# A change to a kernel

A Trainium2 kernel in raw Bass. Each change is traced through the code before it is run; then its result is given, and at the end why.

## The inputs

From the reference program:

~~~python
D_MODEL = 1024
BATCH = 1
SEQ = 256
DEPTH = 2
CHUNK = 64
MIX_WIDTH = D_MODEL
N_MIXERS = 4
GROUP_WIDTH = MIX_WIDTH // N_MIXERS
POOL_WINDOWS = (2, 4, 8, 16)
POOL_GROUP = GROUP_WIDTH // len(POOL_WINDOWS)
SGU_HEADS = 4
SGU_BLOCK = 128
SGU_HEAD_DIM = GROUP_WIDTH // SGU_HEADS
LRU_BLOCKS = 4
LRU_BLOCK_DIM = GROUP_WIDTH // LRU_BLOCKS
CONV_WIDTH = 4
LRU_C = 8.0
HGRN_HEADS = 4
HGRN_HEAD_DIM = GROUP_WIDTH // HGRN_HEADS
N_IN_SLICES = 9
IN_WIDTH = N_IN_SLICES * GROUP_WIDTH
D_FF = 7 * D_MODEL // 2
N_EXPERTS = 8
TOP_K = 2
N_DENSE = (DEPTH + 1) // 2
N_MOE = DEPTH // 2
EPS = 1e-6
MIN_FORGET = 1e-30
kernel_name = 'hybrid_stream_block'
~~~

The reference program's inputs, by name, type and shape:

~~~text
x: float32 [1, 256, 1024]
c: float32 [1, 1024]
w_mod: float32 [2, 1024, 6144]
b_mod: float32 [2, 6144]
norm_mix: float32 [2, 1024]
norm_ffn: float32 [2, 1024]
norm_final: float32 [1024]
w_in: float32 [2, 1024, 2304]
w_out: float32 [2, 1024, 1024]
pool_w: float32 [2, 4, 64, 64]
pool_scale: float32 [2, 256]
pool_out_norm: float32 [2, 256]
sgu_ws: float32 [2, 4, 128, 128]
sgu_b: float32 [2, 4, 128]
sgu_out_norm: float32 [2, 256]
conv_w: float32 [2, 4, 256]
conv_b: float32 [2, 256]
lru_wa: float32 [2, 4, 64, 64]
lru_ba: float32 [2, 256]
lru_wx: float32 [2, 4, 64, 64]
lru_bx: float32 [2, 256]
lru_lambda: float32 [2, 256]
lru_out_norm: float32 [2, 256]
hgrn_gamma: float32 [2, 256]
hgrn_out_norm: float32 [2, 256]
ffn_w1: float32 [1, 1024, 3584]
ffn_w3: float32 [1, 1024, 3584]
ffn_w2: float32 [1, 3584, 1024]
router_w: float32 [1, 1024, 8]
router_b: float32 [1, 8]
moe_w1: float32 [1, 8, 1024, 3584]
moe_w3: float32 [1, 8, 1024, 3584]
moe_w2: float32 [1, 8, 3584, 1024]
~~~

## The kernel

This version passes the check below. Parts that the changes do not touch are left out, as marked.

~~~python
from contextlib import ExitStack
import concourse.bass as bass
from concourse import mybir
P = 128
D = 1024
KB = D // P
T = 256
TT = T // P
DEPTH = 2
G = 256
CB = G // P
HD = 64
NH = G // HD
WINDOWS = (2, 4, 8, 16)
CONV = 4
LRU_C = 8.0
DFF = 7 * D // 2
W = 512
NJ = DFF // W
HB = W // P
NE = 8
SLOTS = P
EPS = 1e-6
MIN_FORGET = 1e-30
C = 16
NC = T // C
CT_ = P // C
RING = 6
EDGE = P + 16
LN_FLOOR = 2.0 ** -60
F32 = mybir.dt.float32
F32R = mybir.dt.float32r
I32 = mybir.dt.int32
ALU = mybir.AluOpType
ACT = mybir.ActivationFunctionType
X = mybir.AxisListType.X
ROWS = {}
_at = 0
for _name, _n in (("norm_mix", KB), ("norm_ffn", KB), ("pool_scale", CB), ("pool_out", CB), ("sgu_out", CB),
                  ("conv_w", CONV * CB), ("conv_b", CB), ("lru_ba", CB), ("lru_bx", CB), ("lambda", CB),
                  ("lru_out", CB), ("hgrn_out", CB), ("gamma", DEPTH * CB),
                  ("b_sh1", KB), ("b_sc1", KB), ("b_sh2", KB), ("b_sc2", KB)):
    ROWS[_name] = (_at, _n)
    _at += _n
NROWS = _at
COLS = {n: i * G for i, n in enumerate(("pa", "pu", "pv", "px", "pg", "dq", "dfz", "di", "dg"))}
GROUPS = ("dfz", "di", "dq", "px", "pg", "pv", "dg", "pu", "pa")
WIN_ORDER = (3, 2, 1, 4, 0)
MOD_PARTS = ("sh1", "sc1", "sh2", "sc2", "g1", "g2")
MOD_COL = {"sh1": 0, "sc1": 1, "g1": 2, "sh2": 3, "sc2": 4, "g2": 5}
FFN_ORDER = ([("w1", 0), ("w3", 0)]
             + [x for j in range(1, NJ) for x in (("w1", j), ("w3", j), ("w2", j - 1))] + [("w2", NJ - 1)])
NCH = len(FFN_ORDER)
GATHER = 4
UNITS = 2 * NCH
HIGHS = 3
assert UNITS % HIGHS == 0
QUARTERS = [u for j in range(NJ + 1) for u in
            ([(w, j, 2 * i + hb) for i in range(2) for w in ("w1", "w3") for hb in range(2)] if j < NJ else [])
            + ([("w2", j - 1, hb) for hb in range(HB)] if j else [])]
QUARTER = {u: m for m, u in enumerate(QUARTERS)}
PAIR = 2
assert PAIR * NCH % RING == 0 and NE % PAIR == 0
GROUPS_OF = [(0, 1), (2, 3), (4, 5), (6,)]
WIDE = 2 * W
def _ups(J):
    halves = range(2) if len(GROUPS_OF[J]) == 2 else range(1)
    return [(w, J, h) for w in ("w1", "w3") for h in halves]
MOE_ORDER = []
for _J in range(len(GROUPS_OF)):
    MOE_ORDER += _ups(_J)
    if _J:
# ... lines 73 to 78 stand in the diff
class Steps:
    def __init__(self, sem, names):
        self.sem, self.names = sem, names
        self.count = 0
        self.index = {n: i + 1 for i, n in enumerate(names)}
    def at(self, name, rep=0):
        return rep * len(self.names) + self.index[name]
    def said(self, name):
        assert self.names[self.count % len(self.names)] == name, (self.names[self.count % len(self.names)], name)
        self.count += 1
N_ROW_LOADS = 17
STORES = 3
FIRST_CONSTS = 10
DVE_K = 6
MIX_CONSTS = 22
N_CONSTS = 81
CHAIN = CB * (NC - 1)
STEPS = {
    "pre_v":
        ("params neg abs min gm gd0 gd1 gs gr p0 p1 c1 lb0 lb1 lbo lbn ls lk0 lk1").split(),
    "pre_a":
        ("c gexp lexp lln").split(),
    "pre_t":
        ("c rows").split(),
    "mod_v":
        ("c0k0 c0k1 c0k2 c0k3 c0k4 c0k5 c0k6 c0k7 c1k0 c1k1 c1k2 c1k3 c1k4 c1k5 c1k6 c1k7").split(),
    "first_v":
        ("c0k0 c0k1 c0k2 c0k3 c0k4 c0k5 c1k0 c1k1 c1k2 c1k3 c1k4 c1k5").split(),
    "mod_t":
        ("sum").split(),
    "mod_e":
        ("add fin").split(),
    "gate_t":
        ("sum").split(),
    "gate_v":
        ("g0 g1").split(),
    "norm_v":
        ("rc0 xn0 rc1 xn1 h2 h3 h6 h7").split(),
    "norm_a":
        ("sq0 rt0 sq1 rt1 h0 h1 h4 h5").split(),
    "norm_t":
        ("t0 t1 t2 t3").split(),
    "mix_v":
        ("wst f0 f1 k0 k1 fa fb kc lf b0 b1 bk kd v vx0 vx1 vx2 vx3 vx4 vx5 vx6 vx7 cv00 cv01 cv02 xc0 "
         "cv10 cv11 cv12 xc1 qt a2 m m0 ix bb hs0 hs1 yc_raw sf0 sf1 mu vc0 vc1 rvr vn0 vn1 yb_raw rec_d "
         "od yd0 yd1 rec_c yc0 yc1 rec_b yb0 yb1 rec_a ya0 ya1").split(),
    "mix_a":
        ("sig lna lnb lnk eb ea kh q kt xp gate_c gv0 gv1 r0 r1 i0 i1 a0 a1 th0 th1 sm gate_d sqc sv0 sv1 "
         "rv gu pa sqd rtd rtc pd sqb rtb ps0 ps1 sqa rta").split(),
    "mix_t":
        ("dfz ws di dq kt px u0 u1 u2 u3 u4 u5 u6 u7 pg pv wa wx sc0 dg pu pa sc1 o z ssd ssc aband ssb "
         "apool ssa wout0 wout1 wout2 wout3").split(),
    "tri_d":
        ("d").split(),
    "tri_e":
        ("e").split(),
    "tri_q":
        ("q").split(),
    "chain_v":
        ("s").split(),
    "res_v":
        ("r0 r1 r2 r3 r4 r5 r6 r7").split(),
    "ffn_v":
        ("a0 a1").split(),
    "ffn_a":
        ("s0 s1").split(),
    "part_a":
        ("h0 h1 a0 a1 a2 a3 a4 a5 a6").split(),
    "part_v":
        ("h0 h1 a0 a1 a2 a3 a4 a5 a6").split(),
    "ffn_h":
        ("q").split(),
    "ffn_l":
        ("q").split(),
    "ffn_u":
        ("q").split(),
    "route_v":
        ("lgt lg max0 eq0 cand0 first0 pick0 lg2 max1 eq1 cand1 first1 pick1 sel diff ch1 ch0 one w1 w2 sw1 sw2 wt ch2 "
         "most most_i idle").split(),
    "route_a":
# ... lines 159 to 196 left out
def hybrid_stream_block(nc, a, out):
    ctx = ExitStack()
    with ctx:
# ... lines 200 to 211 left out
        xn = sb("xn", [P, TT, D])
        y_t = xn[:, :, :].rearrange("p t (b c) -> p (t b) c", c=T)
# ... lines 214 to 217 left out
        ident, ones, head_ones, triu, lower, before, iota_f = (consts[:, i, :] for i in range(7))
# ... lines 219 to 278 left out
        bank = [ctx.enter_context(nc.psum_tensor(f"bank{i}", [P, W], F32)) for i in range(8)]
# ... lines 280 to 298 left out
        gate_t, gate_v = steps("gate_t"), steps("gate_v")
# ... lines 300 to 366 left out
        number = {key: n for n, (key, _, _) in enumerate(chunks)}
# ... lines 368 to 416 left out
        def _(eng):
            for n, (key, src, _) in enumerate(chunks):
# ... lines 419 to 467 left out
        def _(eng):
# ... lines 469 to 488 left out
            made(eng.affine_select(out=ident, in_=ident, compare_op=ALU.is_equal, fill=0.0, base=0,
# ... lines 490 to 526 left out
            for g, win in enumerate(WINDOWS):
# ... lines 528 to 531 left out
                for m, n in ((band_a[:, g, :], EDGE), (band_b[:, g, :], P)):
# ... lines 533 to 536 left out
                    made(eng.tensor_tensor(m[:, 0:P], m[:, 0:P], ident, ALU.subtract))
# ... lines 538 to 553 left out
        def _(eng):
            mm = nc.tensor.matmul
            def row_sum_columns(l, part):
# ... lines 557 to 565 left out
                for k in range(KB):
                    ins = mm(b[:, n * KB + k:n * KB + k + 1], mod_acc[:, n % 2, k * P:(k + 1) * P], ones[:, 0:1],
                             start=not more, stop=True, skip_group_check=more)
                mark(ins.then_inc(mod_t.sem, 1), mod_t, "sum")
            def first_columns(n, half):
                key = ("mod", 0, MOD_PARTS[n], half)
                arrived(eng, key)
                for k in range(DVE_K, KB):
                    for i in range(KB // 2):
                        c = n * KB + half * KB // 2 + i
                        mm(mod_bank(0, n)[:, c:c + 1], wide(key)[:, k, i * P:(i + 1) * P], c_act[:, k:k + 1],
                           start=half == 0 and k == DVE_K and i == 0, stop=False, skip_group_check=True)
            def row_sum_wide(l, which, b):
# ... lines 579 to 581 left out
                for half in range(2):
                    ins = mm(b[half][:, :], ones, mod_acc[:, n % 2, half * W:(half + 1) * W], start=True, stop=True)
                mark(ins.then_inc(gate_t.sem, 1), gate_t, "sum")
            def turn_xn(q):
                for tt in range(TT):
                    eng.wait_ge(norm_v.sem, norm_v.at(f"xn{tt}", q))
                    for b in range(4):
                        for i in range(2):
                            ins = nc.tensor.transpose(bank[4 + b][:, i * T + tt * P:i * T + (tt + 1) * P],
                                                      xn[:, tt, (2 * b + i) * P:(2 * b + i + 1) * P], ident)
# ... lines 592 to 596 left out
            def mixers(l):
                free = {"px": (mix_a, "sig"), "pg": (mix_v, "v"), "pv": (mix_a, "q"), "dg": (mix_a, "xp"),
                        "pu": (mix_a, "gate_c"), "pa": (mix_a, "gv1")}
                def project(name):
# ... lines 601 to 607 left out
                    for i in range(2):
                        for k in range(KB):
                            if name == "dfz" and i == 0 and k % 2 == 0:
                                h_made(2 * l, k)
                            if name in ("di", "pv", "pa"):
                                ins = mm(b[:, i * G:(i + 1) * G], h_t[:, k, i * P:(i + 1) * P], w[:, k, off:off + G],
                                         start=k == 0, stop=k == KB - 1)
                            else:
                                ins = mm(b[:, i * T:(i + 1) * T], w[:, k, off + i * P:off + (i + 1) * P], h_t[:, k, :],
                                         start=k == 0, stop=k == KB - 1)
                    mark(ins.then_inc(mix_t.sem, 1), mix_t, name)
                def channel_sum(b, src, name):
                    for i in range(CB):
                        ins = mm(b[:, 0:T], ones, src[:, i * T:(i + 1) * T], start=i == 0, stop=i == CB - 1)
# ... lines 622 to 624 left out
                for h in range(NH):
                    ins = nc.tensor.transpose(bank[3][:, h * P:(h + 1) * P], ws_t[:, h, :], ident)
# ... lines 627 to 630 left out
                for tt in range(TT):
                    for i in range(CB):
                        ins = nc.tensor.transpose(bank[4][:, tt * G + i * P:tt * G + (i + 1) * P],
                                                  tmp[:, 4, i * T + tt * P:i * T + (tt + 1) * P], ident)
# ... lines 635 to 637 left out
                for n, (i, tt, q) in enumerate((i, tt, q) for i in range(CB) for tt in range(TT) for q in range(2)):
# ... lines 639 to 641 left out
                    ins = mm(b[q * HD:(q + 1) * HD, :], tmp[:, 5, tt * G + h * HD:tt * G + (h + 1) * HD],
# ... lines 643 to 649 left out
                for k, name in ((1, "wa"), (2, "wx")):
                    for i in range(CB):
                        ins = mm(bank[3 + k][:, i * T:(i + 1) * T], blocks[:, k, i, :], tmp[:, 7, i * T:(i + 1) * T],
                                 start=True, stop=True)
                    mark(ins.then_inc(mix_t.sem, 1), mix_t, name)
                def scores(i):
                    for r in range(C):
                        eng.wait_ge(tri_q.sem, tri_q.at("q", (l * CB + i) * C + r))
                        for tt in range(TT):
                            c0 = (tt * CB + i) * 2 * C
                            ins = mm(bank[6][:, c0 + r:c0 + 2 * C:C],
# ... lines 661 to 671 left out
                for tt in range(TT):
                    eng.wait_ge(mix_v.sem, mix_v.at(f"sf{tt}", l))
                    for h in range(NH):
                        q, i = h % 2, h // 2
                        mm(bank[3][q * HD:(q + 1) * HD, i * T + tt * P:i * T + (tt + 1) * P],
# ... lines 677 to 679 left out
                for h in range(NH):
                    q, i = h % 2, h // 2
                    for c in range(1, NC):
                        ins = mm(bank[3][q * HD:(q + 1) * HD, i * T + c * C:i * T + (c + 1) * C],
# ... lines 684 to 690 left out
                for tt in range(TT):
                    for i in range(CB):
                        mm(bank[4][:, i * T + tt * P:i * T + (tt + 1) * P], row_sel[:, i, :], sgu_bias[:, :],
                           start=tt == 0 and i == 0, stop=False, skip_group_check=True)
                for tt in range(TT):
                    for h in range(NH):
                        q, i = h % 2, h // 2
                        ins = mm(bank[4][q * HD:(q + 1) * HD, i * T + tt * P:i * T + (tt + 1) * P],
# ... lines 699 to 707 left out
                mark(mm(bank[7][:, :], head_ones, tmp[:, 2, :], start=True, stop=True).then_inc(mix_t.sem, 1),
# ... lines 709 to 711 left out
                channel_sum(bank[5], tmp[:, 8, :], "ssc")
                eng.wait_ge(mix_a.sem, mix_a.at("pa", l))
                eng.wait_ge(mix_v.sem, mix_v.at("sf1", l))
                eng.wait_ge(s_const, N_CONSTS)
                for g in range(NH):
                    q, i = g % 2, g // 2
                    mm(bank[6][q * HD:(q + 1) * HD, i * T:i * T + EDGE], tmp[:, 11, g * HD:(g + 1) * HD],
                       band_a[:, g, :], start=i == 0, stop=False, skip_group_check=True)
                    ins = mm(bank[6][q * HD:(q + 1) * HD, i * T + P:(i + 1) * T],
                             tmp[:, 11, G + g * HD:G + (g + 1) * HD], band_b[:, g, :],
                             start=False, stop=True, skip_group_check=True)
                mark(ins.then_inc(mix_t.sem, 1), mix_t, "aband")
                eng.wait_ge(mix_a.sem, mix_a.at("sqb", l))
                eng.wait_ge(mix_a.sem, mix_a.at("rtd", l))
                channel_sum(bank[7], tmp[:, 4, :], "ssb")
                eng.wait_ge(mix_a.sem, mix_a.at("pd", l))
                eng.wait_ge(mix_v.sem, mix_v.at("yb_raw", l))
                for i in range(CB):
                    ins = mm(bank[4][:, i * T:(i + 1) * T], blocks[:, 0, i, :], tmp[:, 6, i * T:(i + 1) * T],
                             start=True, stop=True)
                mark(ins.then_inc(mix_t.sem, 1), mix_t, "apool")
                eng.wait_ge(mix_a.sem, mix_a.at("rtb", l))
                row_sum_wide(l, 0, (bank[6], bank[7]))
                eng.wait_ge(mix_a.sem, mix_a.at("sqa", l))
                eng.wait_ge(mix_a.sem, mix_a.at("rtc", l))
                channel_sum(bank[5], tmp[:, 1, :], "ssa")
                for half in range(2):
                    arrived(eng, ("wout", l, half))
                for name in ("gate_d", "gu", "pa"):
                    eng.wait_ge(mix_a.sem, mix_a.at(name, l))
                eng.wait_ge(mix_v.sem, mix_v.at("od", l))
                for n, (name, g) in enumerate((("yc1", 2), ("yd1", 3), ("yb1", 1), ("ya1", 0))):
                    eng.wait_ge(mix_v.sem, mix_v.at(name, l))
                    for tt in range(TT):
                        for half in range(2):
                            for i in range(2 * g, 2 * g + 2):
                                ins = mm(bank[2 * tt + half][:, :], y_t[:, i, tt * P:(tt + 1) * P],
                                         wide(("wout", l, half))[:, i, :], start=n == 0 and i == 2 * g,
                                         stop=n == 3 and i == 2 * g + 1)
                            if n == 3:
                                mark(ins.then_inc(mix_t.sem, 1), mix_t, f"wout{2 * tt + half}")
                if l:
                    eng.wait_ge(res_v.sem, res_v.at("r2", 2 * l))
                    row_sum_wide(l, 1, (bank[0], bank[1]))
            def ffn():
                for m, (kind, j, hb) in enumerate(QUARTERS):
                    if m == 4:
                        row_sum_wide(0, 1, (bank[6], bank[7]))
                    eng.wait_ge(ffn_l.sem, ffn_l.at("q", m))
                    w_h, w_l = quarter_high(m), quarter(ring_low, QUARTERS[m])
                    if kind != "w2":
                        i = hb // 2
                        b = bank[i] if kind == "w1" else bank[2 + i]
                        if hb % 2 == 0 and j:
                            if kind == "w1":
                                eng.wait_ge(ffn_a.sem, ffn_a.at(f"s{i}", j - 1))
                            else:
                                eng.wait_ge(ffn_v.sem, ffn_v.at(f"a{i}", j - 1))
                        if kind == "w1" and hb == 0 and 3 <= j < 7:
                            eng.wait_ge(mod_e.sem, mod_e.at("fin", 4 + j - 3))
                        for k in range(KB):
                            if m == 0 and k % 4 == 0:
                                eng.wait_ge(part_v.sem, part_v.at(f"h{k // 4}"))
                            o = b[:, hb % 2 * T:(hb % 2 + 1) * T]
                            mm(o, w_h[:, k, :], h_high[:, k, :], start=k == 0, stop=False)
                            mm(o, w_l[:, k, :], h_high[:, k, :], start=False, stop=False)
                            ins = mm(o, w_h[:, k, :], h_low[:, k, :], start=False, stop=k == KB - 1)
                    else:
                        if hb == 0:
                            if j == 0:
                                eng.wait_ge(gate_v.sem, gate_v.at("g1", 1))
                            if 1 <= j < 5:
                                row_sum_columns(1, MOD_PARTS[j - 1])
                            eng.wait_ge(part_v.sem, part_v.at(f"a{j}"))
                        high = gated_high(j)[:, hb // 2, hb % 2 * T:(hb % 2 + 1) * T]
                        low_ = tmp_r[:, 2 + 2 * (j % 2) + hb // 2, hb % 2 * T:(hb % 2 + 1) * T]
                        for tt in range(TT):
                            for half in range(2):
                                o, c, t = bank[4 + 2 * tt + half][:, :], slice(half * W, (half + 1) * W), slice(tt * P, (tt + 1) * P)
                                mm(o, high[:, t], w_h[:, 0, c], start=j == 0 and hb == 0, stop=False)
# ... lines 792 to 797 stand in the diff
                    if k % 2 == 0:
                        h_made(3, k)
                    ins = mm(bank[2][0:NE, 0:T], router[:, k, :], h_t[:, k, :], start=k == 0, stop=k == KB - 1)
                mark(ins.then_inc(route_t.sem, 1), route_t, "rows")
                eng.wait_ge(route_v.sem, route_v.at("lgt", 0))
                for tt in range(TT):
# ... lines 804 to 809 stand in the diff
                ins = mm(bank[2][:, 64 + NE:64 + 2 * NE], before, route[:, 8, 1, :], start=False, stop=True)
                mark(ins.then_inc(route_t.sem, 1), route_t, "pos")
# ... lines 812 to 817 stand in the diff
                    for tt in range(TT):
                        ins = mm(b[:, k * P:(k + 1) * P], xn[:, tt, (first + k) * P:(first + k + 1) * P],
                                 dispatch[:, u, tt, :], start=tt == 0, stop=tt == TT - 1)
                mark(ins.then_inc(gather_t.sem, 1), gather_t, name)
            def experts(q):
                eng.wait_ge(disp_v.sem, disp_v.at("d1", q * NE))
                gather(bank[4], 0, 0, "g0")
                gather(bank[5], 0, 4, "g1")
                if q:
                    eng.wait_ge(slot_a.sem, slot_a.at("spread"))
                if q == 0:
                    for g in range(NE // PAIR):
                        for u in range(PAIR):
                            one_expert(q, g, u)
                else:
                    with eng.Fori(0, NE // PAIR) as g:
                        for u in range(PAIR):
                            one_expert(q, g, u)
                combine(combined(q, expert(q, 0, NE)))
            def one_expert(q, g, u):
                r = expert(q, g, u)
                old = combined(q, r)
                def three(out_, x_h, x_l, w_h, w_l, first, last):
                    mm(out_, x_h, w_h, start=first, stop=False)
                    mm(out_, x_h, w_l, start=False, stop=False)
                    return mm(out_, x_l, w_h, start=False, stop=last)
                def up(J, name, first):
                    n_j = len(GROUPS_OF[J])
                    cols = n_j * W
                    per = KB // 2 // n_j
                    for half in range(n_j):
                        if J == 0 and name == "w1":
                            eng.wait_ge(fill_v.sem, fill_v.at("lb" if half else "la", r))
                        i = MOE_ORDER.index((name, J, half))
                        w_l = moe_low(u, i).rearrange("p (k n) -> p k n", n=cols)
                        for part in range(2):
                            m = 2 * i + part
                            w_h = w_high[:, m % HIGHS, :].rearrange("p (k n) -> p k n", n=cols)
                            eng.wait_ge(low_made, unit_at(r, m))
                            for kk in range(per):
                                k = (2 * half + part) * per + kk
                                for jj in range(n_j):
                                    c = slice(jj * W, (jj + 1) * W)
                                    ins = three(bank[first + jj][:, :], x_high[:, u % 2, k, :], x_low[:, u % 2, k, :],
                                                w_h[:, kk, c], w_l[:, part * per + kk, c], k == 0, k == KB - 1)
                            ins.then_inc(unit_used, 1)
                def turn(j):
                    eng.wait_ge(moe_v.sem, moe_v.at(f"m{j}", r))
                    for hb in range(W // P):
                        ins = nc.tensor.transpose(bank[6 + j % 2][:, hb * P:(hb + 1) * P],
                                                  act_m[:, j % 2, hb * P:(hb + 1) * P], ident)
                    mark(ins.then_inc(moe_t.sem, 1), moe_t, f"t{j}")
                def down(j):
                    i = MOE_ORDER.index(("w2", j, 0))
                    eng.wait_ge(moe_v.sem, moe_v.at(f"al{j}", r))
                    w_l = moe_low(u, i).rearrange("p (b n) -> p b n", n=D)
                    for part in range(2):
                        m = 2 * i + part
                        w_h = w_high[:, m % HIGHS, :].rearrange("p (b n) -> p b n", n=D)
                        eng.wait_ge(low_made, unit_at(r, m))
                        for half in range(2):
                            c = slice(half * W, (half + 1) * W)
                            for bb in range(HB // 2):
                                hb = part * HB // 2 + bb
                                h = slice(hb * P, (hb + 1) * P)
                                ins = three(bank[4 + half][:, :], act_high[:, j % 2, h], act_low[:, j % 2, h],
                                            w_h[:, bb, c], w_l[:, hb, c], j == 0 and hb == 0,
                                            j == NJ - 1 and hb == HB - 1)
                        ins.then_inc(unit_used, 1)
                def last_down(j):
                    i = MOE_ORDER.index(("w2", j, 0))
                    eng.wait_ge(moe_v.sem, moe_v.at(f"al{j}", r))
                    w_l = moe_low(u, i).rearrange("p (b n) -> p b n", n=D)
                    for half in range(2):
                        c = slice(half * W, (half + 1) * W)
                        for part in range(2):
                            m = 2 * i + part
                            w_h = w_high[:, m % HIGHS, :].rearrange("p (b n) -> p b n", n=D)
                            eng.wait_ge(low_made, unit_at(r, m))
                            for bb in range(HB // 2):
# ... lines 898 to 913 left out
                for tt in range(TT):
                    ins = nc.tensor.transpose(bank[7][:, tt * P:(tt + 1) * P], dispatch[:, u, tt, :], ident)
# ... lines 916 to 957 left out
            def combine(rep):
                for tt, half, b in COMBINE:
                    if tt == 0:
                        eng.wait_ge(comb_a.sem, comb_a.at(f"yh{half}", rep))
                    mm(bank[b][:, :], spread[:, tt * P:(tt + 1) * P], y_high[:, half * W:(half + 1) * W],
# ... lines 963 to 965 left out
                    mark(mm(bank[b][:, :], spread[:, tt * P:(tt + 1) * P], y_low[:, half * W:(half + 1) * W],
# ... lines 967 to 969 left out
            mark(nc.tensor.transpose(bank[2][:, 0:KB], c_row[:, :], ident[0:KB, 0:KB]).then_inc(pre_t.sem, 1),
# ... lines 971 to 976 left out
            for l in range(DEPTH):
                turn_xn(2 * l)
                if l == 0:
                    eng.wait_ge(s_rows, 16 * N_ROW_LOADS)
                    for ll in range(DEPTH):
                        ins = nc.tensor.transpose(bank[3][:, ll * P:ll * P + NROWS], prow[:, ll, :], ident[0:NROWS, 0:NROWS])
# ... lines 983 to 998 left out
        def _(eng):
# ... lines 1000 to 1035 left out
                    done(eng, tt_(mod_tmp[:, :], b, bias, ALU.add).then_inc(mod_e.sem, 1), mod_e, "add", rep)
# ... lines 1037 to 1050 left out
            def norm_x(q):
                for tt in range(TT):
# ... lines 1053 to 1055 left out
                    done(eng, ts_(xn[:, tt, :], x[:, tt, :], norm_s[:, 2, tt:tt + 1], None, ALU.mult).then_inc(norm_v.sem, 1),
                         norm_v, f"xn{tt}", q)
# ... lines 1058 to 1254 left out
            def ffn():
# ... lines 1256 to 1260 left out
                for m, (kind, j, hb) in enumerate(QUARTERS):
                    if m >= HIGHS:
                        quarter_rest(m)
                    if m >= 2 and QUARTERS[m - 2][0] == "w3" and QUARTERS[m - 2][2] % 2 == 1:
                        _, jj, hh = QUARTERS[m - 2]
# ... lines 1266 to 1526 left out
        def _(eng):
# ... lines 1528 to 1654 left out
            def ffn():
# ... lines 1656 to 1660 left out
                for m, (kind, j, hb) in enumerate(QUARTERS):
# ... lines 1662 to 1664 left out
                    if m >= HIGHS and QUARTERS[m - HIGHS][0] == "w1" and QUARTERS[m - HIGHS][2] % 2 == 1:
                        _, jj, hh = QUARTERS[m - HIGHS]
# ... lines 1667 to 1873 left out
~~~

## The check

Each version is built for the chip and then run in the instruction-level simulator with its race detector on. The run must end, and the outputs must be finite and agree with the reference within bounds. A version can fail by a data race, a semaphore race, a deadlock, NaN or inf, wrong values, a read of memory that it has not written, or a refusal by the build. The simulator fills memory that was never written with NaN and refuses most reads of bytes that still belong to an earlier tile. The race detector takes semaphore waits and drains, with what follows from them, as order. Queue order serves between TensorE's matmuls and transposes, except in the row-tile case below; on another engine it does not order a compute instruction's write after an earlier compute instruction's read, whatever the distance. It also counts as data races, when nothing orders them, two engines on one PSUM bank and 32-partition quadrant, reads included; two matmuls from different row tiles of one tiling mode into one bank and quadrant; and two Pool instructions in which different Q7 cores both read or both write the same 16 partitions, the cores being counted from each operand's start partition. A wait on an engine's compute instruction covers its earlier compute instructions. Most reads of SBUF or PSUM bytes last written under another tensor's name are refused, padding included.

## Change 1, to the kernel above

~~~diff
--- before.py
+++ after.py
@@ -73,6 +73,7 @@
         MOE_ORDER += [("w2", j, 0) for j in GROUPS_OF[_J - 1]]
 MOE_ORDER += [("w2", j, 0) for j in GROUPS_OF[-1]]
 assert len(MOE_ORDER) == NCH
+IDLE_BANK = 0
 COMBINE = ((0, 0, 6), (1, 0, 4), (0, 1, 7), (1, 1, 5))
 def last_unit(kind, J):
     return max(2 * i + 1 for i, c in enumerate(MOE_ORDER) if c[:2] == (kind, J))
@@ -792,6 +793,9 @@
                                 mm(o, high[:, t], w_l[:, 0, c], start=False, stop=False)
                                 ins = mm(o, low_[:, t], w_h[:, 0, c], start=False, stop=j == NJ - 1 and hb == HB - 1)
                     mark(ins.then_inc(ffn_u.sem, 1), ffn_u, "q")
+            def keep_busy(b, count):
+                for _ in range(count):
+                    mm(b[:, 0:W], ident, xn[:, 0, 0:W], start=True, stop=True)
             def routing():
                 eng.wait_ge(s_router, 32)
                 for k in range(KB):
@@ -804,6 +808,7 @@
                     ins = nc.tensor.transpose(bank[3][:, tt * NE:(tt + 1) * NE], logits_t[:, tt * P:(tt + 1) * P],
                                               ident[0:NE, 0:NE])
                 mark(ins.then_inc(route_t.sem, 1), route_t, "logits")
+                keep_busy(bank[2], 3)
                 eng.wait_ge(route_v.sem, route_v.at("sel", 0))
                 mm(bank[2][:, 64:64 + NE], before, route[:, 8, 0, :], start=True, stop=True)
                 mm(bank[2][:, 64 + NE:64 + 2 * NE], ones, route[:, 8, 0, :], start=True, stop=False)
@@ -812,6 +817,7 @@
                 mm(bank[3][:, 64:64 + NE], ones, route[:, 8, 0, :], start=True, stop=False)
                 ins = mm(bank[3][:, 64:64 + NE], ones, route[:, 8, 1, :], start=False, stop=True)
                 mark(ins.then_inc(route_t.sem, 1), route_t, "most")
+                keep_busy(bank[IDLE_BANK], 3)
                 eng.wait_ge(gate_v.sem, gate_v.at("g1", 2 * DEPTH - 1))
             def gather(b, u, first, name):
                 for k in range(4):
~~~

### Trace

1. The hunks in order.
 - Hunk 1 adds the module constant `IDLE_BANK = 0`.
 - Hunk 2 adds `keep_busy(b, count)`: `count` matmuls into `b[:, 0:W]`, with `ident` stationary and `xn[:, 0, 0:W]` moving, both flags set. It adds no wait and no increment.
 - Hunk 3 calls it on `bank[2]`, three times, between the mark of `"logits"` and the wait on `route_v` `"sel"`.
 - Hunk 4 calls it on `bank[0]`, three times, between the mark of `"most"` and the wait on `gate_v.at("g1", 2 * DEPTH - 1)`.

2. Is the matmul legal? `ident` is `consts[:, 0, :]`, [128, 128], and `xn[:, 0, 0:512]` is [128, 512]. The output is 128 x 512 fp32, or 2048 bytes per partition, which is one whole bank; the Trainium skill's PSUM page allows exactly that. `turn_xn` already passes `xn` and `ident` to TensorE, and `channel_sum` already uses a constant (`ones`) as stationary operand. The definition precedes `routing` in the same function, so the name resolves.

3. Are the `xn` bytes written, and under that name? For layer 1's second norm, q = 3, `turn_xn` does `eng.wait_ge(norm_v.sem, norm_v.at(f"xn{tt}", q))` before transposing `xn[:, tt, ...]`, and `h_made(3, k)` in `routing` depends on those transposes. `y_t` is a view of the same tensor, so its name agrees. After routing, `gather` still reads `xn` as token rows. The bytes are written and kept.

4. Hunk 3, bank 2. Earlier contents: `wout2` of layer 1, then the eight k trips into `bank[2][0:NE, 0:T]` marked `"rows"`. Does someone still read those rows when the filler overwrites them? The queue has passed `eng.wait_ge(route_v.sem, route_v.at("lgt", 0))`; the transposes then take `logits_t` from SBUF, so `lgt` is the read of bank 2 and it has finished. Layer 1's residual reads of bank 2 precede the norm that yields `xn`, hence precede `rows`. VectorE may meanwhile read `bank[3]` for `lg`, a different bank.

5. Does the filler disturb the later sums in bank 2? After `sel`, `mm(bank[2][:, 64:64 + NE], before, ..., start=True, stop=True)` overwrites columns 64..71. Then `bank[2][:, 72:80]` starts with `start=True` and is completed with `start=False` from `before`. The filler runs earlier in the same queue, with K = 128 and therefore the same full row tile. The has_written bits it sets are cleared by the next `start=True`. Nothing stale is added, so hunk 3 is harmless.

6. Hunk 4, bank 0: who used it last? At the end of `mixers(1)`: `eng.wait_ge(res_v.sem, res_v.at("r2", 2 * l))`, then `row_sum_wide(l, 1, (bank[0], bank[1]))`. With half = 0 this writes all 512 columns of `bank[0]`, with half = 1 `bank[1]`, then marks `gate_t` `"sum"`. This is the fourth gate sum (layers 0 and 1, two each), so rep 3. Its consumer is `gate_v`, `"g0 g1"`, at rep 3. `2 * DEPTH - 1` = 3, and two names per rep make the awaited value 3 * 2 + 2 = 8.

7. So is `bank[0]` idle at the new call? The line that says the gate sum has been taken out is `eng.wait_ge(gate_v.sem, gate_v.at("g1", 2 * DEPTH - 1))`, and the three matmuls stand just above it. In the earlier order, the first printed overwrite of bank 0 after the gate sum is the experts' `up` with `first + jj`, after this wait. The added write has moved ahead of the release.

8. Could another wait cover it? TensorE has passed `route_v` `lgt` and `sel`, and the norm's xn and h waits. A wait on a VectorE instruction covers VectorE's earlier ones, so if `g0` at rep 3 is issued before `sel`, the read is ordered. The VectorE line placing that gate copy is left out. What the printed code shows is a separate wait after the last routing matmul, and the value is a gate needed only when the expert output is combined. A copy issued before `sel` would make that wait do nothing. Nothing printed orders `g0` ahead of the filler.

9. Consequence if `g0` comes later: TensorE writes bank 0 in all four quadrants while or before VectorE reads it. That is a collision or a lost gate sum, the gate becoming rows of normalised x. The unordered pair of accesses is met before any wrong output. No hang arises, since the filler adds no wait and the semaphore counts are unchanged.

10. Weighing: hunks 1 to 3 close, hunk 3 by the `lgt` wait. Hunk 4 overwrites a bank whose reader is awaited only on the next line. The remaining chance of passing is that VectorE takes the gate before `sel`, which no printed line settles. The forecast is a data race on `bank[0]` between the filler matmuls and the `gate_v` read of rep 3.

Verdict before the run: it fails with a data race (chance of passing: 27 in 100).

### Result

The version failed with a data race.

~~~text
PsumBankConflict: PSUM bank conflict (core 0): DVE READ(bank0) and the earlier PE WRITE(bank0) both use PSUM bank 0, partitions 0-31, and nothing orders them: the earlier instruction is PE instruction #2586 and engine DVE is only synchronized with PE instructions through #2583.
Prior Instruction I-4007 :  PE Matmult out=[dt.float32@bank0_set:[[512, 128], [1, 512]]] in=[dt.float32@xn_set:[[2048, 128], [1, 512]], dt.float32@consts_set:[[896, 128], [1, 128]]] start_tensor_calc=True stop_tensor_calc=True tile_size=(128, 128) tile_position=(0, 0) 
Current Instruction I-12434 : DVE TensorTensor wait:S[gate_t]>=4 out=[dt.float32@gate_row_set:[[1024, 128], [1, 512]]] in=[dt.float32@bank0_set:[[512, 128], [1, 512]], dt.float32@gate_row_set:[[1024, 128], [1, 512]]] op=AluOpType.add  update:S[gate_v]++1
~~~

## Trying a fix

Step 7 found this. PE instruction #2586 is a filler of hunk 4; DVE's `gate_row` add I-12434, which waits only for `gate_t` 4 and increments `gate_v`, is synchronized with PE through #2583. The filler must follow the `g1` wait.

~~~diff
--- before.py
+++ after.py
@@ -818,6 +818,6 @@
                 ins = mm(bank[3][:, 64:64 + NE], ones, route[:, 8, 1, :], start=False, stop=True)
                 mark(ins.then_inc(route_t.sem, 1), route_t, "most")
+                eng.wait_ge(gate_v.sem, gate_v.at("g1", 2 * DEPTH - 1))
                 keep_busy(bank[IDLE_BANK], 3)
-                eng.wait_ge(gate_v.sem, gate_v.at("g1", 2 * DEPTH - 1))
             def gather(b, u, first, name):
                 for k in range(4):
~~~

The wait for `gate_v` 8 covers both gate reads before the filler overwrites bank 0. The filler still stands ahead of the experts' `disp_v` wait, and `up` later opens bank 0 with start=True on the same engine. Counts and waits are unchanged, so no deadlock is added. The filler in bank 2 follows `lgt`, which should cover the row reads. A fault there hidden by this one is the small remaining risk. Chance of passing: 94 in 100.

The patched version passed the check.

The patch cures the fault: the run confirms that the fillers in `bank[0]` are ordered once they follow the `g1` wait (the patched version was not run on a chip). It gives up the fillers during that wait, a part of the change. The cause's "must follow the `g1` wait" is too strong: a bank that no engine still reads would also serve above the wait. The `bank[2]` fillers passed with it; no run tested them alone.

## Why change 1 failed

The rule comes from the check, and the PSUM page states it for the chip: two engines on one bank and quadrant collide, with no arbitration. In the passing kernel, `eng.wait_ge(gate_v.sem, gate_v.at("g1", 2 * DEPTH - 1))` kept PE off banks 0 and 1.

A chip can be harmed (not run): the accesses may collide, or the add may take rows of `xn` in place of the first half of the gate sum.

The trace in hindsight. The forecast was right. Steps 6 and 7 decided it, and both hold. Step 8 left open whether the left-out VectorE gate add came before `sel`; the message settles that it is unordered with the filler. Step 8 calls that read a copy, and step 9 has the gate become rows of normalised x; the message shows an add of `bank[0]` to `gate_row`, so those rows would replace only the first half of the gate sum in that add. Step 4's account of the readers of bank 2 rested partly on left-out residual lines; the patched version keeps those fillers and passes.

To carry over. When filler matmuls are put into a gap before a wait, check whether that wait or a later one releases the PSUM bank that they overwrite, and which engine still has to read it.
